# A change to a kernel

A Trainium2 kernel in Tile. Each change is traced through the code before it is run; then its result is given, and at the end why.

## The inputs

From the reference program:

~~~python
D_MODEL = 1024
BATCH = 1
SEQ = 1024
DEPTH = 1
DEC_BATCH = 8
DEC_SEQ = 1
PAST_LEN = 8192
PAGE_SIZE = 128
S5_WIDTH = D_MODEL // 2
S5_GROUP = 16
S5_GROUPS = S5_WIDTH // S5_GROUP
S5_STATE = 64
DT_MIN = 1e-3
DT_MAX = 1e-1
RWKV_HEAD = 64
RWKV_WIDTH = D_MODEL // 2
RWKV_HEADS = RWKV_WIDTH // RWKV_HEAD
W_LORA = 64
A_LORA = 64
G_LORA = 128
N_SHIFT = 3 * RWKV_WIDTH + W_LORA + A_LORA + G_LORA
RWKV_SPLITS = (RWKV_WIDTH, 2 * RWKV_WIDTH, 3 * RWKV_WIDTH, 3 * RWKV_WIDTH + W_LORA, 3 * RWKV_WIDTH + W_LORA + A_LORA)
N_IN = S5_WIDTH + N_SHIFT + 2 * D_MODEL
D_FF = 128 * ((8 * D_MODEL // 3 + 127) // 128)
N_MOD = 9
NORM_EPS = 1e-6
GN_EPS = 64e-5
kernel_name = 'hybrid_s5_rwkv7_macaron_adaln_step'
_first_inputs = setup_inputs
_narrow_inputs = setup_inputs
~~~

The reference program's inputs, by name, type and shape:

~~~text
x_prompt: float32 [1, 1024, 1024]
x_sample: float32 [8, 1, 1024]
c_prompt: float32 [1, 1024]
c_sample: float32 [8, 1024]
state_s5_re: float32 [8, 32, 64]
state_s5_im: float32 [8, 32, 64]
state_wkv: float32 [8, 8, 64, 64]
state_shift: float32 [8, 1792]
w_ada: float32 [1024, 9216]
b_ada: float32 [9216]
g_ffn1: float32 [1024]
g_mix: float32 [1024]
g_ffn2: float32 [1024]
g_final: float32 [1024]
ffn1_w1: float32 [1024, 2816]
ffn1_w3: float32 [1024, 2816]
ffn1_w2: float32 [2816, 1024]
ffn2_w1: float32 [1024, 2816]
ffn2_w3: float32 [1024, 2816]
ffn2_w2: float32 [2816, 1024]
w_in: float32 [1024, 4352]
mu_shift: float32 [1792]
s5_lam_re: float32 [32, 64]
s5_lam_im: float32 [32, 64]
s5_log_dt: float32 [32]
s5_b_re: float32 [32, 64, 16]
s5_b_im: float32 [32, 64, 16]
s5_c_re: float32 [32, 16, 64]
s5_c_im: float32 [32, 16, 64]
s5_d: float32 [512]
s5_glu_v: float32 [512, 1024]
s5_glu_g: float32 [512, 1024]
rwkv_w0: float32 [512]
rwkv_w2: float32 [64, 512]
rwkv_a0: float32 [512]
rwkv_a2: float32 [64, 512]
rwkv_g2: float32 [128, 512]
rwkv_k_k: float32 [512]
rwkv_k_a: float32 [512]
rwkv_r_k: float32 [8, 64]
rwkv_ln_w: float32 [512]
rwkv_ln_b: float32 [512]
rwkv_proj: float32 [512, 1024]
w_out: float32 [1024, 1024]
~~~

## The kernel

This version passes the check below. Parts that the changes do not touch are left out, as marked.

~~~python
import math
from contextlib import ExitStack
from itertools import cycle
import numpy as np
import concourse.bacc as bacc
import concourse.bass as bass
import concourse.tile as tile
from concourse import mybir
from concourse.bass_utils import run_bass_kernel_spmd
F32 = mybir.dt.float32
F32R = mybir.dt.float32r
I32 = mybir.dt.int32
U32 = mybir.dt.uint32
AF = mybir.ActivationFunctionType
ALU = mybir.AluOpType
AX = mybir.AxisListType
PSUM = bass.MemoryType.PSUM
DRAM = bass.MemoryType.DRAM
P = 128
D = 1024
KD = D // P
NP = 1024
NB = 8
T = NP + NB
CH = T // 3
LP = NP - 2 * CH
FF = 2816
NF = FF // P
NORM_EPS = 1e-6
GN_EPS = 64e-5
HS = (slice(0, 64), slice(64, 128))
CF = (("ident", P), ("ones", P), ("bones", P), ("su", 64), ("ui", 64), ("up", P), ("i64", 64))
CF_W = sum(w for _, w in CF)
def host_consts():
# ... lines 35 to 49 left out
    return np.ascontiguousarray(cf)
def cs(c):
    return slice(c * CH, (c + 1) * CH)
class Net:
    def __init__(self, tc, ins, outs, ctx):
        self.tc = tc
        self.nc = tc.nc
        self.i = ins
        self.o = outs
        self.io = {**ins, **outs}
        self.ctx = ctx
        self.n = 0
        self.gates = {}
        self.a = {}
    def nm(self, s):
        self.n += 1
        return f"{s}_{self.n}"
    def pool(self, ctx, name, bufs=1, space=None, side=None):
        kw = dict(name=name, bufs=bufs)
        if space is not None:
            kw["space"] = space
        if space is not DRAM:
            kw["reuse_waits"] = "tile"
        if side is not None:
            kw["side"] = side
        return ctx.enter_context(self.tc.tile_pool(**kw))
    def t(self, pool, shape, tag, dt=F32, bufs=None):
        kw = {} if bufs is None else {"bufs": bufs}
        return pool.tile(list(shape), dt, name=self.nm(tag), tag=tag, **kw)
# ... lines 79 to 97 left out
    def split(self, hi, lo, src):
        nc = self.nc
        nc.scalar.copy(hi, src)
        nc.vector.tensor_sub(lo, src, hi.bitcast(F32))
    def wload(self, *srcs, pool=None):
        nc = self.nc
        wp, (nr, nw) = pool or self.wp
# ... lines 105 to 115 left out
    def wcols(self, w, j, n=P):
        return self.wload(w[:, j * n:(j + 1) * n].rearrange("(k p) f -> p k f", p=P))
    def dense(self, terms, c, cols=None):
        nc = self.nc
        cols = cs(c) if cols is None else cols
        n = cols.stop - cols.start
        pt = self.t(self.pp, [P, n], next(self.banks))
        last = len(terms) - 1
        for q, (wh, wl, xh, xl) in enumerate(terms):
            nc.tensor.matmul(pt, wh, xh[:, cols], start=q == 0, stop=False)
            nc.tensor.matmul(pt, wh, xl[:, cols], start=False, stop=False)
            nc.tensor.matmul(pt, wl, xh[:, cols], start=False, stop=q == last)
        return pt
    def tr(self, out, in_):
        k = in_.shape[0]
        self.nc.tensor.transpose(out, in_, self.ident[:k, :k])
# ... lines 132 to 144 left out
        pt = self.t(self.pp, [P, KD, 9], "mm")
# ... lines 146 to 149 left out
        pt = self.t(self.pp, [P, 104], "mm")
# ... lines 151 to 161 left out
        pt = self.t(self.pp, [P, 512], "ada")
# ... lines 163 to 181 left out
    def norm_params(self, q, ks):
        nc = self.nc
        a = self.a[q]
        n = ks.stop - ks.start
        sc = self.mod[:, 24 * q + 8 + ks.start:24 * q + 8 + ks.stop, :]
        nc.vector.scalar_tensor_tensor(
            a[:, ks, :], sc, 1.0, self.gn[:, 8 * q + ks.start:8 * q + ks.stop].unsqueeze(2).to_broadcast([P, n, 9]),
            op0=ALU.add, op1=ALU.mult)
    def gate_params(self, q, mul):
        nc = self.nc
        if q not in self.gates:
            g = self.gates[q] = self.t(self.cp, [P, 8, 9], f"modG{q}")
            nc.vector.tensor_scalar(g, self.mod[:, 24 * q + 16:24 * q + 24, :], mul, None, op0=ALU.mult)
        return self.gates[q]
    def rsqrt(self, pt, scale, eps_col, pool, floor=None, n=CH, m=P, tmp=None):
        nc = self.nc
        sfx = "" if n == CH else str(n)
# ... lines 199 to 220 left out
        pt = self.t(self.pp, [P, CH], tag)
# ... lines 222 to 247 left out
    def norm_steps(self, h, q, pool, params=True):
        self.a[q] = self.t(self.cp, [P, 8, 9], f"modA{q}")
        if params:
            self.norm_params(q, slice(0, 8))
        rs = {}
        def scale(c, tag):
            rs[c] = self.rstd_chunk(h, c, pool, tag)
        return scale, lambda c, xh, xl: self.norm_apply(h, q, c, rs.pop(c), xh, xl, pool)
    def resid(self, h, hin, pt, g, d, c):
        nc = self.nc
        np_ = LP if c == 2 else CH
        c0 = c * CH
        nc.vector.scalar_tensor_tensor(
            h[d][:, c0:c0 + np_], pt[:, :np_], g[:, d, 0:1], hin[d][:, c0:c0 + np_],
            op0=ALU.mult, op1=ALU.add)
        if c == 2:
            tm = self.t(self.cp, [P, NB], "resid_s", bufs=4)
            nc.vector.tensor_mul(tm, pt[:, LP:], g[:, d, 1:9])
            nc.vector.tensor_add(h[d][:, NP:], tm, hin[d][:, NP:])
    def ffn(self, h, q, w1, w3, w2, xh, xl, gp, groups, hooks=None, wp2=None, wide=None):
        nc = self.nc
        def hidden(a1, a3, gh, gl, c):
            p1 = self.dense([(a1[0][:, k], a1[1][:, k], xh[k], xl[k]) for k in range(KD)], c)
            p3 = self.dense([(a3[0][:, k], a3[1][:, k], xh[k], xl[k]) for k in range(KD)], c)
            s = self.t(gp, [P, CH], "silu", bufs=2)
            nc.scalar.activation(s, p1, AF.Silu)
            nc.vector.tensor_mul(s, s, p3)
            self.split(gh[:, cs(c)], gl[:, cs(c)], s)
            if hooks is not None:
                next(hooks, None)
        def out(b, gt, c):
            g = self.gate_params(q, 0.5)
            for d in range(KD):
                ds_ = slice(d * P, (d + 1) * P)
                p2 = self.dense([(b[e][0][:, ds_], b[e][1][:, ds_], *gt[e]) for e in range(len(gt))], c)
                self.resid(h, h, p2, g, d, c)
        tiles = lambda: [self.t(gp, [P, T], tg, F32R, bufs=3) for tg in ("gh", "gl")]
        load2 = lambda fs: [self.wload(w2[f * P:(f + 1) * P, :], pool=wp2) for f in fs]
        for fs in groups:
            aw, gt, b = {}, {}, None
            for step in wide or ("H.0", "H.1", "O0", "O1", "O2"):
                if callable(step):
                    step()
                elif step[0] == "O":
                    b = b or load2(fs)
                    out(b, [gt[e] for e in range(len(fs))], int(step[1]))
                else:
                    cc, e = step[1:].split(".")
                    for e in (range(len(fs)) if e == "*" else (int(e),)):
                        if e not in aw:
                            aw[e] = self.wcols(w1, fs[e]), self.wcols(w3, fs[e])
                            gt[e] = tiles()
                        for c in (range(3) if cc == "" else (int(cc),)):
                            hidden(*aw[e], *gt[e], c)
# ... lines 302 to 393 left out
    def cmul(self, ore, oim, are, aim, bre, bim, t1, eng=None):
        e = eng or self.nc.vector
        e.tensor_mul(ore, are, bre)
        e.tensor_mul(t1, aim, bim)
        e.tensor_sub(ore, ore, t1)
        e.tensor_mul(oim, are, bim)
        e.tensor_mul(t1, aim, bre)
        e.tensor_add(oim, oim, t1)
# ... lines 402 to 417 left out
        pt = self.t(self.pp, [P, 3, 16], "ada")
# ... lines 419 to 530 left out
    def s5_quarter(self, qd, X, Xs, us, Z, h0, zs, dbc, pool, tag):
# ... lines 532 to 553 left out
        S = self.t(pool, [P, 4, 2, 144], "q_S")
        for gp in range(4):
# ... lines 556 to 561 left out
        R = self.t(pool, [P, 4, 2, P], "q_R")
# ... lines 563 to 571 left out
        for gp in range(4):
# ... lines 573 to 575 left out
        H = self.t(pool, [P, 4, 2, P + 1], "q_H")
# ... lines 577 to 621 left out
    def s5_mix(self, X, usT, zout, pool, tag="mm"):
        nc, v, i = self.nc, self.nc.vector, self.i
        self.s5_fin = self.t(pool, [P, 2, 16], "s5_fin", bufs=1)
        self.s5_xs = self.t(pool, [P, 2, NB, 16], "s5_xs", bufs=1)
        dbc = self.t(pool, [P, 512], "s5_dbc", bufs=1)
        nc.scalar.dma_start(dbc, i["s5_d"].rearrange("(o c) -> o c", o=1).to_broadcast([P, 512]))
        h0 = self.t(pool, [P, 2, NB, 16], "s5_h0", bufs=1)
        for z, nm in enumerate(("state_s5_re", "state_s5_im")):
            hr = self.t(pool, [P, P], "s5_hr", bufs=1)
            nc.scalar.dma_start(hr, i[nm].rearrange("b (gp g2) n -> (b gp) (g2 n)", g2=2))
            pt = self.t(self.pp, [P, P], tag)
            self.tr(pt, hr)
            v.tensor_copy(h0[:, z].rearrange("p b g -> p (b g)"), pt)
        Xs = self.t(pool, [16, 8, 8, 16], "s5_Xs", bufs=1)
        nc.gpsimd.memset(Xs, 0.0)
        us2 = self.t(pool, [P, 4, 16], "s5_us2", bufs=1)
        v.memset(us2, 0.0)
        pt = self.t(self.pp, [NB, 512], tag)
        for ct in range(4):
            self.tr(pt[:, ct * P:(ct + 1) * P], usT[:, ct, :])
        us = self.t(pool, [16, 2, 512], "s5_us", bufs=1)
        v.tensor_copy(us[0:NB, 0, :], pt)
        v.tensor_copy(us2[:, :, 8:16], usT)
        pt = self.t(self.pp, [16, 512], tag)
        for ct in range(4):
            self.tr(pt[:, ct * P:(ct + 1) * P], us2[:, ct, :])
        v.tensor_copy(us[:, 1, :], pt)
        zs = self.t(pool, [NB, 512], "s5_zs", bufs=1)
        Z = self.t(pool, [P, 8, 512], "s5_Z", bufs=1)
        for qd in range(4):
            self.s5_quarter(qd, X, Xs, us, Z, h0, zs, dbc, pool, tag)
        for ct in range(4):
            z = self.t(pool, [P, T], "s5_z", bufs=1)
            for hf in range(2):
                pt = self.t(self.pp, [P, 4, P], tag)
                for q in range(4):
                    self.tr(pt[:, q, :], Z[:, hf * 4 + q, ct * P:(ct + 1) * P])
                nc.scalar.copy(z[:, 0:NP].rearrange("p (q t) -> p t q", t=8)[:, hf * 4:hf * 4 + 4, :], pt)
            pt = self.t(self.pp, [P, NB], tag)
            self.tr(pt, zs[:, ct * P:(ct + 1) * P])
            v.tensor_copy(z[:, NP:], pt)
            zout(ct, z)
        for z, (a, b) in enumerate((("s5_re_prompt", "s5_re_sample"), ("s5_im_prompt", "s5_im_sample"))):
            pt = self.t(self.pp, [P, 2, P], tag)
            self.tr(pt[:16, 0, :], self.s5_fin[:, z, :])
            self.tr(pt[:, 1, :], self.s5_xs[:, z].rearrange("p b g -> p (b g)"))
            so = self.t(pool, [P, 2, P], "s5_so", bufs=1)
            v.tensor_copy(so[:16, 0, :], pt[:16, 0, :])
            v.tensor_copy(so[:, 1, :], pt[:, 1, :])
            nc.sync.dma_start(self.o[a].rearrange("o (gp g2) n -> (o gp) (g2 n)", g2=2), so[:16, 0, :])
            nc.sync.dma_start(self.o[b].rearrange("b (gp g2) n -> (b gp) (g2 n)", g2=2), so[:, 1, :])
    def rw_init(self, rows, keep, tag):
        nc, v, i = self.nc, self.nc.vector, self.i
        for q, nm in enumerate(("rwkv_w0", "rwkv_a0", "rwkv_k_k", "rwkv_k_a", "rwkv_ln_w", "rwkv_ln_b")):
            nc.sync.dma_start(rows[4 * q:4 * q + 4, :], i[nm].rearrange("(p c) -> p c", c=P))
        nc.sync.dma_start(rows[24:28, :], i["rwkv_r_k"].rearrange("(p h) c -> p (h c)", h=2))
        pt = self.t(self.pp, [P, 28], tag)
        self.tr(pt, rows)
        vec = self.t(keep, [P, 32], "rw_vec")
        v.tensor_copy(vec[:, 0:28], pt)
        v.tensor_scalar(vec[:, 28:32], vec[:, 12:16], -1.0, 1.0, op0=ALU.mult, op1=ALU.add)
        self.rv = {n: vec[:, 4 * q:4 * q + 4] for q, n in
                   enumerate(("w0", "a0", "kk", "ka", "lnw", "lnb", "rk", "ka1"))}
        wa2 = self.t(keep, [P, 2, 512], "rw_wa2")
        nc.gpsimd.memset(wa2, 0.0)
        nc.sync.dma_start(wa2[0:64, 0, :], i["rwkv_w2"])
        nc.sync.dma_start(wa2[64:128, 1, :], i["rwkv_a2"])
        g2 = self.t(keep, [P, 512], "rw_g2")
        nc.sync.dma_start(g2, i["rwkv_g2"])
        self.wa2, self.g2w = wa2, g2
    def rw_clear(self, pool):
        nc = self.nc
        zero = self.t(pool, [64, 4, 64], "kf", bufs=2)
        nc.gpsimd.memset(zero, 0.0)
        for tri in self.sInv:
            for x in tri[1:]:
                for h in range(2):
                    nc.sync.dma_start(self.inv_half(x, h), zero)
    def rw_lora(self, wad, gd):
        nc = self.nc
        nc.scalar.activation(wad[0:64, :], wad[0:64, :], AF.Tanh)
        nc.scalar.activation(gd, gd, AF.Sigmoid)
        self.wad, self.sgd = wad, gd
    @staticmethod
    def inv_half(x, h):
        return x.rearrange("(j h r) -> j h r", j=4, h=2)[:, h, 0:4096].rearrange("j (p c) -> p j c", c=64)
    @staticmethod
    def inv_diag(x):
        return x.rearrange("(q r) -> q r", r=1040)[:, 0:1024].rearrange("q (t s) -> q t s", s=64)[:, :, 0:16]
# ... lines 711 to 713 left out
        nc.scalar.activation(sw, sw, AF.Tanh, scale=0.5 * math.exp(-0.5))
# ... lines 715 to 726 left out
    def rw_part(n):
        pp, qd = divmod(n, 8)
        return slice(128 * qd, 128 * qd + 128), [(2 * pp + a, slice(128 * a, 128 * a + 128)) for a in range(2)]
    def rw_prep(self, n, pool):
# ... lines 731 to 733 left out
        new = lambda tag, bufs=1: self.t(pool, [P, 256], tag, bufs=bufs)
# ... lines 735 to 737 left out
        pt = self.t(self.pp, [P, 2, 256], "sv")
# ... lines 739 to 749 left out
        c3 = lambda x: x.rearrange("p (c t) -> p c t", t=64)
        def scan(dst):
            def f(e, r):
                v.memset(dst[:, :, 0:1], 1.0)
                v.tensor_mul(dst[:, :, 1:65], c3(e), c3(r))
                for c in range(4):
                    v.tensor_tensor_scan(dst[:, c, 1:65], dst[:, c, 1:65], zero, 1.0, op0=ALU.mult, op1=ALU.add)
            return f
# ... lines 758 to 771 left out
    def rw_solve(self, n, q, pool):
        nc, v, gp = self.nc, self.nc.vector, self.nc.gpsimd
        qd = n % 8
        tok, pairs = self.rw_part(n)
        opp = HS[::-1]
# ... lines 777 to 780 left out
        R = self.t(pool, [P, 4, 2, 64], "R", bufs=2)
        W = self.t(pool, [P, 4, 2, 2, 64], "W", bufs=3)
# ... lines 783 to 806 left out
        for h, (hs, op, pm) in enumerate(zip(HS, opp, pms)):
            nc.scalar.copy(At[hs], pm[hs, :, 0])
            v.tensor_mul(W[op, :, 0, h], pm[op, :, 0], mk(self.k["su"][op], 64))
            v.tensor_mul(W[:, :, 1, h], pm[:, :, 1], mk(self.k["ui"], P))
        Au = []
        sA, sX, sY = self.sInv[n % 2]
        for h, hs in enumerate(HS):
            nc.sync.dma_start(self.inv_half(sA, h), At[hs])
        qa = self.t(pool, [32, 16, 16], "qa")
# ... lines 816 to 828 left out
        X, Y = (self.t(pool, [P, 4, 64], tag, bufs=2) for tag in ("Xs", "Ys"))
        for z, (dr, t) in enumerate(((sX, X), (sY, Y))):
            nc.sync.dma_start(self.inv_diag(dr), qx[:, z])
            for h, hs in enumerate(HS):
                nc.sync.dma_start(t[hs], self.inv_half(dr, h))
        for z in range(2):
            au = self.t(pool, [P, 4, 64], f"Au{z}")
            gp.tensor_mul(au, At, mk(self.k["up"][:, 64 * z:64 * z + 64], P))
            Au.append(au)
        return dict(W=W, rs=rs, bk=bk, Au=Au, X=X, Y=Y, r=r, dT=dT)
    def rw_quad(self, n, q, sv, pool):
        nc, v = self.nc, self.nc.vector
        tok, pairs = self.rw_part(n)
        opp = HS[::-1]
        vv = self.t(pool, [P, 256], "vq", bufs=2)
        for p, ts in pairs:
            nc.sync.dma_start(vv[:, ts], self.mix_src(p, 2, tok))
        vx = self.t(pool, [P, 5, 64], "vx", bufs=2)
        nc.gpsimd.memset(vx[HS[0], 0], 0.0)
        nc.gpsimd.memset(vx[HS[1], 4], 0.0)
        vxf = vx.rearrange("p c t -> p (c t)")
        for p, ts in pairs:
            nc.sync.dma_start(vxf[HS[0], 64 + ts.start:64 + ts.stop], self.mix_src(p, 2, tok)[HS[0]])
            nc.sync.dma_start(vxf[HS[1], ts], self.mix_src(p, 2, tok)[HS[1]])
        pk = self.t(self.pp, [P, 4, P], "qd")
        for j in range(4):
            self.tr(pk[:, j], sv["bk"][:, j])
        WS = self.t(pool, [P, 4, P], "WS", bufs=2)
        nc.scalar.copy(WS, pk)
        pv = self.t(self.pp, [P, 4, P], "qd")
        for j in range(4):
            self.tr(pv[:, j], vxf[:, 64 * j:64 * j + P])
        SUV = self.t(pool, [P, 4, 2, 2, 64], "SUV", bufs=2)
        for h, (hs, op) in enumerate(zip(HS, opp)):
            nc.scalar.copy(SUV[op, :, h], pv[op, :, hs].unsqueeze(2).to_broadcast([64, 4, 2, 64]))
        rk = self.t(pool, [P, 256], "rk")
        for p, ts in pairs:
            v.scalar_tensor_tensor(rk[:, ts], sv["r"][:, ts], self.rv["rk"][:, p:p + 1], q["kp"][:, ts],
                                   op0=ALU.mult, op1=ALU.mult)
        pb = self.t(self.pp, [P, 256], "qd")
        nc.tensor.matmul(pb, self.k["bones"], rk, start=True, stop=True)
        bon = self.t(pool, [P, 256], "bon", bufs=2)
        v.tensor_mul(bon, pb, vv)
        X, Y = sv["X"], sv["Y"]
        i64 = self.k["i64"].unsqueeze(1).to_broadcast([P, 4, 64])
        def prod(l, r, to=HS):
            pt = self.t(self.pp, [P, 4, 64], "qd")
            for j in range(4):
                for hs, t in zip(HS, to):
                    nc.tensor.matmul(pt[t, j], l[hs, j], r[hs, j], start=True, stop=True)
            return pt
        for z in range(2):
            Pm = self.t(pool, [P, 4, 64], "Pm")
            v.tensor_add(Pm, prod(sv["Au"][z], X), i64)
            if z == 0:
                X2 = self.t(pool, [P, 4, 64], "X2")
                nc.scalar.copy(X2, prod(Y, Pm))
                X = X2
            Y2 = self.t(pool, [P, 4, 64], f"Y{z}", bufs=1 + z)
            nc.scalar.copy(Y2, prod(Pm, Y, opp if z else HS))
            Y = Y2
        return dict(W=sv["W"], WS=WS, rs=sv["rs"], Y=Y, SUV=SUV, dT=sv["dT"], bon=bon)
    def rw_chain(self, m, nxt, pool):
        nc, v = self.nc, self.nc.vector
        py = self.t(self.pp, [P, 2, 4, 64], "y")
        pc = self.t(self.pp, [P, 4, 2, 64], "ch")
        mm = nc.tensor.matmul
        SUV, W, WS, Y, rs = (m[x] for x in ("SUV", "W", "WS", "Y", "rs"))
        hh = list(zip(range(2), HS, HS[::-1]))
        for c in range(2):
            px, pu, ps = (pc[:, (3 * c + k) % 4] for k in range(3))
            js = ((0, c), (1, 2 + c))
            both = lambda x: x.rearrange("p (a c) t -> p c a t", a=2)[:, c]
            for a, j in js:
                for h, hs, op in hh:
                    mm(px[op, a], W[:, j, 0, h], SUV[:, j, h, 0], start=True, stop=True)
            x0 = self.t(pool, [P, 2, 64], "x0", bufs=2)
            nc.scalar.copy(x0, px)
            for a, j in js:
                for h, hs, op in hh:
                    mm(pu[hs, a], Y[op, j], x0[op, a], start=True, stop=True)
            v.tensor_copy(both(SUV[HS[0], :, 0, 1]), pu[HS[0]])
            nc.scalar.copy(both(SUV[HS[1], :, 1, 1]), pu[HS[1]])
            for a, j in js:
                for h, hs, op in hh:
                    mm(ps[hs, a], WS[:, j, hs], SUV[:, j, h, 1], start=True, stop=True)
            for a, j in js:
                for h, hs, op in hh:
                    dst = SUV[hs, j + 1, h, 0] if c == 0 else nxt(a, h, hs)
                    v.scalar_tensor_tensor(dst, SUV[hs, j, h, 0], m["dT"][hs, a, c:c + 1], ps[hs, a],
                                           op0=ALU.mult, op1=ALU.add)
            for a, j in js:
                for h, hs, op in hh:
                    mm(py[hs, 0, j], W[:, j, 1, h], SUV[:, j, h, 1], start=True, stop=False)
                for h, hs, op in hh:
                    mm(py[hs, 0, j], rs[hs, j], SUV[hs, j, h, 0], start=False, stop=True)
        return py
    def rw_tail(self, n, py, bon, pool):
# ... lines 927 to 938 left out
        v.tensor_mul(y, y, bc(self.rsqrt(s2, 1.0 / 64, 1, pool, n=4)))
        pt, pg = (py[:, z].rearrange("p j t -> p (j t)") for z in (1, 0))
        for j in range(4):
            for hs in HS:
                nc.tensor.matmul(py[hs, 1, j], y[hs, j], self.ident[hs, hs], start=True, stop=True)
        o = self.t(pool, [P, 256], "t_o", bufs=2)
        for p, ts in pairs:
            v.tensor_scalar(o[:, ts], pt[:, ts], self.rv["lnw"][:, p:p + 1], self.rv["lnb"][:, p:p + 1],
                            op0=ALU.mult, op1=ALU.add)
        v.tensor_add(o, o, bon)
        for p, ts in pairs:
            nc.tensor.matmul(pg[:, ts], self.g2w[:, p * P:(p + 1) * P], self.sgd[:, tok], start=True, stop=True)
        v.tensor_mul(o, o, pg)
        for p, ts in pairs:
            nc.sync.dma_start(self.sO[p][:, tok], o[:, ts])
    def rw_run(self, pool):
        nc, v = self.nc, self.nc.vector
        q, sv, mq = {}, {}, {}
        def quad(n):
            mq[n] = self.rw_quad(n, q.pop(n), sv.pop(n), pool)
            if n % 8 == 0:
                for h, hs in enumerate(HS):
                    for a in range(2):
                        v.memset(mq[n]["SUV"][hs, 2 * a, h, 0], 0.0)
        for s in range(-5, 16):
            if s + 1 == 0:
                quad(0)
            if s >= 0:
                if s < 15:
                    quad(s + 1)
                if s % 8 < 7:
                    nxt = lambda a, h, hs: mq[s + 1]["SUV"][hs, 2 * a, h, 0]
                else:
                    so = self.t(pool, [P, 2, 64], "So", bufs=2)
                    nxt = lambda a, h, hs: so[hs, a]
                py = self.rw_chain(mq[s], nxt, pool)
                last = mq[s]["dT"][:, :, 2:3]
                self.rw_tail(s, py, mq.pop(s)["bon"], pool)
                if s % 8 == 7:
                    v.tensor_mul(so, so, last.to_broadcast([P, 2, 64]))
                    pt = self.t(self.pp, [P, 2, 64], "ch")
                    for hs in HS:
                        for a in range(2):
                            nc.tensor.matmul(pt[hs, a], so[hs, a], self.ident[hs, hs], start=True, stop=True)
                    so = self.t(pool, [P, 2, 64], "So", bufs=2)
                    v.tensor_copy(so, pt)
                    for a, (p, _) in enumerate(self.rw_part(s)[1]):
                        nc.sync.dma_start(self.o["wkv_prompt"][0, 2 * p:2 * p + 2].rearrange("h i j -> (h i) j"), so[:, a])
            if 0 <= s + 3 < 16:
                sv[s + 3] = self.rw_solve(s + 3, q[s + 3], pool)
            if s + 5 < 16:
                q[s + 5] = self.rw_prep(s + 5, pool)
    def rw_sample_vectors(self, pool, tag="sv"):
        nc, v = self.nc, self.nc.vector
        smp = slice(NP, T)
# ... lines 994 to 999 left out
        for w, dst in enumerate((r, kf, vv)):
# ... lines 1001 to 1003 left out
        pt = ps([P, 2, 4, NB])
# ... lines 1005 to 1032 left out
    def rw_sample(self, pool, keep, tag="mm"):
# ... lines 1034 to 1041 left out
        S = []
# ... lines 1043 to 1054 left out
        for ib in range(2):
# ... lines 1056 to 1067 left out
            v.tensor_add(si, si, x)
            for ih, hs in enumerate(HS):
                c0 = 2048 * ih + 1024 * ib
                nc.sync.dma_start(st("wkv_sample")[:, c0:c0 + 1024], si[hs].rearrange("p i j -> p (i j)"))
            v.tensor_mul(x, si, row(4))
            v.reduce_sum(yr[:, i16], x, axis=AX.X)
        sy = self.sS.rearrange("r c -> (r c)")[0:4096].rearrange("(r c) -> r c", c=64)
        for ih, hs in enumerate(HS):
            nc.sync.dma_start(sy[:, 32 * ih:32 * ih + 32], yr[hs])
        yo = self.t(pool, [32, P], "smo", bufs=1)
        nc.sync.dma_start(yo, sy.rearrange("(r h) c -> r (h c)", h=2))
        pt = ps([P, 32])
# ... lines 1080 to 1083 left out
        pt = ps([P, NB, 4])
        nc.tensor.matmul(fl(pt), self.k["bones"], fl(tmp), start=True, stop=True)
        v.tensor_mul(bon, pt, vv)
        pt = ps([P, NB, 4])
        nc.tensor.matmul(fl(pt), self.k["bones"], fl(y), start=True, stop=True)
        v.scalar_tensor_tensor(y, pt, -1.0 / 64, y, op0=ALU.mult, op1=ALU.add)
        v.tensor_mul(tmp, y, y)
        pt = ps([P, 32])
# ... lines 1092 to 1096 left out
        pt = ps([P, 4, NB])
# ... lines 1098 to 1103 left out
    def mix_init(self, pool, sp):
        nc, v, i = self.nc, self.nc.vector, self.i
        mu = self.t(pool, [P, 14], "mu")
        shT = self.t(pool, [P, 14, NB], "shT")
        last = self.t(pool, [P, 14, 9], "last")
        self.mu, self.shT, self.last = mu, shT, last
        self.edge = self.t(pool, [P, 14], "edge")
        rows = self.t(sp, [14, P], "mu_rows")
        nc.scalar.dma_start(rows, i["mu_shift"].rearrange("(j c) -> j c", c=P))
        sh = self.t(sp, [NB * 14, P], "sh_rows")
        nc.scalar.dma_start(sh, i["state_shift"].rearrange("b (j c) -> (b j) c", c=P))
        pt = self.t(self.pp, [P, (NB + 1) * 14], "ada")
        self.tr(pt[:, 0:14 * NB], sh)
        self.tr(pt[:, 14 * NB:], rows)
        v.tensor_copy(mu, pt[:, 14 * NB:])
        v.tensor_copy(shT, pt[:, 0:14 * NB].rearrange("p (b j) -> p j b", j=14))
    def rwkv_tiles(self, js, xh, xl, pool, dst=None, after=None):
        nc, v = self.nc, self.nc.vector
        ws = [self.wcols(self.i["w_in"], 4 + j) for j in js]
        for c in range(3):
            for j, w in zip(js, ws):
                pt = self.dense([(w[0][:, k], w[1][:, k], xh[k], xl[k]) for k in range(KD)], c)
                cur = self.t(pool, [P, CH + 1], "gate")
                if c == 0:
                    v.memset(cur[:, 0:1], 0.0)
                else:
                    v.tensor_copy(cur[:, 0:1], self.edge[:, j:j + 1])
                nc.scalar.copy(cur[:, 1:], pt)
                if c < 2:
                    v.tensor_copy(self.edge[:, j:j + 1], cur[:, CH:])
                to = (dst or {}).get(j)
                d = self.t(pool, [P, CH + 1], "gate")[:, 0:CH] if to is None else to[:, cs(c)]
                n = LP if c == 2 else CH
                v.tensor_sub(d[:, 0:n], cur[:, 0:n], cur[:, 1:n + 1])
                if c == 2:
                    v.tensor_sub(d[:, LP:], self.shT[:, j, :], cur[:, LP + 1:])
                    v.tensor_copy(self.last[:, j, :], cur[:, LP:])
                v.scalar_tensor_tensor(d, d, self.mu[:, j:j + 1], cur[:, 1:], op0=ALU.mult, op1=ALU.add)
                if to is None:
                    nc.sync.dma_start(self.sMix[j][:, cs(c)], d)
            if after is not None:
                after(c)
    def shift_out(self, pool):
        nc = self.nc
        for j in range(0, 14, 2):
            so = self.t(pool, [P, CH + 1], "gate")[0:9, 0:256]
            pt = self.t(self.pp, [9, 2, P], "mm")
            for q in range(2):
                self.tr(pt[:, q, :], self.last[:, j + q, :])
            nc.scalar.copy(so.rearrange("b (j c) -> b j c", c=P), pt)
            nc.sync.dma_start(self.o["shift_prompt"][:, j * P:(j + 2) * P], so[0:1])
            nc.sync.dma_start(self.o["shift_sample"][:, j * P:(j + 2) * P], so[1:9])
    def s5_in(self, xh, xl, X, usT, pool):
        nc, v = self.nc, self.nc.vector
        ws = []
        for q in range(4):
            src = self.i["w_in"][q * 256:(q + 1) * 256, 0:512].rearrange("(k p) f -> p k f", p=P)
            hi, lo = self.wload(src)
            ws += [(hi[:, 0], lo[:, 0]), (hi[:, 1], lo[:, 1])]
        def proj(cols):
            pt = self.t(self.pp, [P, 512], "mm")
            for k in range(KD):
                a, b = xh[k][:, cols], xl[k][:, cols]
                nc.tensor.matmul(pt, a, ws[k][0], start=k == 0, stop=False)
                nc.tensor.matmul(pt, a, ws[k][1], start=False, stop=False)
                nc.tensor.matmul(pt, b, ws[k][0], start=False, stop=k == KD - 1)
            return pt
        for s in range(8):
            pt = proj(slice(s, NP, 8))
            nc.scalar.copy(X[:, :, s, :], pt.rearrange("p (g c) -> p g c", c=16))
        pt = proj(slice(T - P, T))
        us = self.t(pool, [P, 512], "s5_us", bufs=1)
        v.tensor_copy(us, pt)
        pq = self.t(self.pp, [P, 4, P], "mm")
        for ct in range(4):
            self.tr(pq[:, ct, :], us[:, ct * P:(ct + 1) * P])
        v.tensor_copy(usT, pq[:, :, P - NB:])
    def gate_tiles(self, js, xh, xl, pool, after=None):
        nc = self.nc
        ws = [self.wcols(self.i["w_in"], 18 + j) for j in js]
        for c in range(3):
            for j, w in zip(js, ws):
                pt = self.dense([(w[0][:, k], w[1][:, k], xh[k], xl[k]) for k in range(KD)], c)
                g = self.t(pool, [P, CH + 1], "gate")[:, 0:CH]
                nc.scalar.activation(g, pt, AF.Sigmoid)
                nc.sync.dma_start(self.sGate[j][:, cs(c)], g)
            if after is not None:
                after(c)
    def glu_tile(self, d, z, pool, pool2=None):
        nc, v = self.nc, self.nc.vector
        col = lambda nm: self.i[nm][:, d * P:(d + 1) * P].rearrange("(k p) f -> p k f", p=P)
        hi, lo = self.wload(col("s5_glu_v"), col("s5_glu_g"))
        for c in range(3):
            pg = self.dense([(hi[:, 4 + k], lo[:, 4 + k], *z[k]) for k in range(4)], c)
            sg = self.t(pool, [P, CH + 1], "gate")[:, 0:CH]
            with self.tc.high_priority(offset=30000):
                nc.scalar.activation(sg, pg, AF.Sigmoid)
            pv = self.dense([(hi[:, k], lo[:, k], *z[k]) for k in range(4)], c)
            ga = self.t(pool2 or pool, [P, CH + 1], "gate")[:, 0:CH]
            nc.sync.dma_start(ga, self.sGate[d][:, cs(c)])
            with self.tc.high_priority(offset=30000):
                v.tensor_mul(sg, sg, pv)
            (nc.gpsimd if pool2 else v).tensor_mul(sg, sg, ga)
            (nc.gpsimd if pool2 else nc.sync).dma_start(self.sMs[d][:, cs(c)], sg)
    def merge(self, h, o, mtile, pools, wp2, before, after):
        nc, v = self.nc, self.nc.vector
        g = self.gate_params(1, 1.0)
        for grp in range(4):
            ms = []
            ds2 = (2 * grp, 2 * grp + 1)
            for d in ds2:
                hi, lo = self.wload(self.i["rwkv_proj"][:, d * P:(d + 1) * P].rearrange("(k p) f -> p k f", p=P))
                mh, ml = mtile(d), mtile(d)
                for c in range(3):
                    gb, m5 = (self.t(pool, [P, CH + 1], "gate")[:, 0:CH] for pool in pools)
                    nc.sync.dma_start(gb, self.sGate[8 + d][:, cs(c)])
                    nc.sync.dma_start(m5, self.sMs[d][:, cs(c)])
                    pt = self.dense([(hi[:, k], lo[:, k], *o[k]) for k in range(4)], c)
                    v.tensor_mul(gb, gb, pt)
                    v.tensor_add(gb, gb, m5)
                    self.split(mh[:, cs(c)], ml[:, cs(c)], gb)
                ms.append((mh, ml))
                if grp == 0 and d == 0:
                    before()
            b = [self.wload(self.i["w_out"][d * P:(d + 1) * P, :], pool=wp2) for d in ds2]
            for c in range(3):
                for d in range(KD):
                    ds_ = slice(d * P, (d + 1) * P)
                    p2 = self.dense([(b[e][0][:, ds_], b[e][1][:, ds_], *ms[e]) for e in range(2)], c)
                    self.resid(h, h, p2, g, d, c)
                if grp == 3:
                    after(c)
class PsumTags:
    def __init__(self, net, ctx, name, bufs):
        self.pool = net.pool(ctx, name, 1, PSUM)
        self.bufs = bufs
    def tile(self, shape, dt, name=None, tag=None):
        return self.pool.tile(shape, dt, name=name, tag=tag, bufs=self.bufs[tag])
def hybrid_step(tc, ins, outs):
    with ExitStack() as ctx:
        N = Net(tc, ins, outs, ctx)
        nc = tc.nc
        N.consts()
        N.dp = N.pool(ctx, "scratch", 1, DRAM)
        N.sMix = [N.t(N.dp, [P, T], f"sMix{j}") for j in range(12)]
        N.sGate = [N.t(N.dp, [P, T], f"sGate{j}") for j in range(16)]
        N.sMs = [N.t(N.dp, [P, T], f"sMs{j}") for j in range(8)]
        N.sInv = [[N.t(N.dp, [32 * 1040], f"sInv{j}{z}") for z in range(3)] for j in range(2)]
        N.sS = N.t(N.dp, [64, 384], "sS")
# ... lines 1253 to 1256 left out
        def xtiles(side):
            return [N.t(xp, [P, T], f"x{side}", F32R, bufs=8) for _ in range(8)]
        s1, bg, nm = ExitStack(), ExitStack(), ExitStack()
        N.wp = N.pool(s1, "w1"), (2, 3)
        N.banks = cycle(["mm"])
        N.pp = PsumTags(N, s1, "pp1", {"mm": 6, "ada": 2})
        hp = N.pool(s1, "h1")
        h = [N.t(hp, [P, T], f"h{k}") for k in range(KD)]
        ml = N.pool(ctx, "mixv", side="right")
        adap = N.pool(bg, "ada", 6, side="right")
        xh, xl = xtiles("a"), xtiles("b")
        lp, np_ = N.pool(nm, "ld", 1, side="right"), N.pool(nm, "nm1", side="right")
        gp = N.pool(s1, "g1")
        w123 = lambda n: [ins[f"ffn{n}_w{j}"] for j in (1, 3, 2)]
        groups = [(f, f + 1) for f in range(0, NF, 2)]
        N.ada_init(lp)
        N.load_x(h, 0, lp)
        scale, apply = N.norm_steps(h, 0, np_, params=False)
        for hf in range(2):
            for _ in N.ada_steps([hf * 512, 1024 + hf * 512], adap):
                pass
            N.norm_params(0, slice(4 * hf, 4 * hf + 4))
            if hf == 0:
                scale(0, "mm")
                N.load_x(h, 1, lp)
        def chunk(c):
            def f():
                if c == 2:
                    N.load_x(h, 2, lp)
                scale(c, "mm")
                apply(c, xh, xl)
            return f
        def background():
            for _ in range(3):
                yield
            for q, _ in enumerate(N.ada_steps([2048, 2560], adap)):
                if q % 3 == 2:
                    yield
            for r in range(3):
                yield from N.ada_steps([3072 + 2048 * r + 512 * q for q in range(4)], adap)
            N.mix_init(ml, s5p)
            yield from N.s5_prep(s5p)
        hooks = background()
        apply(0, xh, xl)
        N.ffn(h, 0, *w123(1), xh, xl, gp, groups[:1], hooks, wide=(
            "H0.0", chunk(1), "H1.0", chunk(2), "H2.0", "H.1", "O0", "O1", "O2"))
        nm.close()
        s5p = N.pool(bg, "s5p", side="right")
        N.ffn(h, 0, *w123(1), xh, xl, gp, groups[1:-1], hooks)
        for _ in hooks:
            pass
        bg.close()
        s2 = ExitStack()
        mp = N.pool(s2, "mix", 4, side="right")
        w2 = N.pool(s2, "w2", side="right"), (1, 2)
        scale, apply = N.norm_steps(h, 1, N.pool(s1, "nm2"))
        N.ffn(h, 0, *w123(1), xh, xl, gp, groups[-1:], wide=(
            "H.*", "O0", "O1", lambda: scale(0, "ada"), "O2", lambda: apply(0, xh, xl), lambda: scale(1, "ada")))
        N.mix_src = lambda p, w, tok: N.sMix[w * 4 + p][:, tok]
        N.wp = w2
        def late(c):
            if c == 0:
                apply(1, xh, xl)
                scale(2, "ada")
            elif c == 1:
                apply(2, xh, xl)
                for k in range(KD):
                    nc.sync.dma_start(sH[k], h[k])
        N.rwkv_tiles((4, 0), xh, xl, mp, after=late)
        s1.close()
        wl = N.pool(s2, "lora", side="right")
        wad = N.t(wl, [P, T], "wad")
        gd = N.t(wl, [P, T], "gd")
        with ExitStack() as st:
            N.pp = PsumTags(N, st, "pp2", {"mm": 4, "s5": 4})
            with ExitStack() as s5:
                sp = N.pool(s5, "s5")
                X = N.t(sp, [P, 32, 8, 16], "s5_X")
                usT = N.t(sp, [P, 4, NB], "s5_usT")
                with ExitStack() as s5w:
                    N.wp = N.pool(s5w, "w5"), (2, 5)
                    N.rwkv_tiles((12, 13), xh, xl, mp, {12: wad, 13: gd})
                    N.rw_lora(wad, gd)
                    N.rw_init(N.t(mp, [P, CH + 1], "gate")[0:28, 0:P], wl, "mm")
                    N.s5_in(xh, xl, X, usT, N.pool(s5w, "s5i"))
                    N.wp = w2
                N.s5_mix(X, usT, lambda ct, z: nc.sync.dma_start(sZ[ct], z), N.pool(s5, "s5m"), "s5")
            for q in (8, 5, 1, 9, 6, 2, 10):
                N.rwkv_tiles((q,), xh, xl, mp)
        sp = ExitStack()
        N.pp = PsumTags(N, sp, "pp3", {"mm": 2, "sv": 2, "qd": 2, "ch": 1, "y": 1})
        with ExitStack() as st:
            rp = N.pool(st, "rw")
            N.rw_clear(rp)
            mark = tc.tile_snap_priority()
            for q in (7, 3, 11):
                N.rwkv_tiles((q,), xh, xl, mp)
            with tc.high_priority(offset=tc.tile_snap_priority() - mark + 10000):
                N.rw_run(rp)
        for j in range(14):
            N.gate_tiles((j,), xh, xl, mp)
            if j == 1:
                N.shift_out(mp)
        def reload(tiles, src, c):
            for k in range(4):
                raw = N.t(mp, [P, CH + 1], "gate")[:, 0:CH]
                nc.sync.dma_start(raw, src[k][:, cs(c)])
                N.split(tiles[2 * k][:, cs(c)], tiles[2 * k + 1][:, cs(c)], raw)
        def reload_z(c):
            with tc.high_priority(offset=30000):
                reload(xh, sZ, c)
        N.banks = cycle(["mm", "sv", "mm", "qd"])
        N.gate_tiles((14, 15), xh, xl, mp, reload_z)
        z, o = (list(zip(x[0::2], x[1::2])) for x in (xh, xl))
        for d in range(2):
            N.glu_tile(d, z, mp)
        sp.close()
        N.banks = cycle(["mm"])
        N.pp = PsumTags(N, ctx, "pp4", {"mm": 7, "sm": 1})
        mg = N.pool(s2, "mg", 4, side="right")
        for c in range(2):
            reload(xl, sO, c)
        with ExitStack() as st:
            N.rw_sample_vectors(wl, "sm")
            N.rw_sample(N.pool(st, "sm", side="right"), wl, "sm")
        for d in range(2, KD):
            N.glu_tile(d, z, mp, mg)
        reload(xl, sO, 2)
        w3 = N.pool(ctx, "w3"), (1, 2)
        hp = N.pool(ctx, "h3")
        h = [N.t(hp, [P, T], f"h3{k}") for k in range(KD)]
        load_h = lambda: [nc.sync.dma_start(h[k], sH[k]) for k in range(KD)]
        with ExitStack() as nm:
            scale, apply = N.norm_steps(h, 2, N.pool(nm, "nm3"))
            with ExitStack() as st:
                m3 = N.pool(st, "m3", 4)
                mt = lambda d: N.t(xp, [P, T], "xa", F32R, bufs=8) if d < 6 else N.t(m3, [P, T], "m3", F32R)
                N.merge(h, o, mt, (mp, mg), w3, load_h, lambda c: scale(0, "sm") if c == 1 else None)
            s2.close()
            xh, xl = xtiles("b"), xtiles("a")
            apply(0, xh, xl)
            scale(1, "sm")
            N.wp = N.pool(ctx, "wF2", side="right"), (2, 4)
            N.ffn(h, 2, *w123(2), xh, xl, N.pool(nm, "g20"), groups[:1], wp2=w3, wide=(
                "H0.*", lambda: apply(1, xh, xl), lambda: scale(2, "sm"), "H1.*", lambda: apply(2, xh, xl), "H2.*",
                "O0", "O1", "O2"))
        gp = N.pool(ctx, "g2")
        N.ffn(h, 2, *w123(2), xh, xl, gp, groups[1:-1], wp2=w3)
        fp = N.pool(ctx, "fin")
        gf = N.t(fp, [P, D], "gf")
        nc.sync.dma_start(gf, ins["g_final"].rearrange("(o c) -> o c", o=1).to_broadcast([P, D]))
        fin = lambda c: lambda: N.final_out(h, c, fp, gf)
        N.ffn(h, 2, *w123(2), xh, xl, gp, groups[-1:], wp2=w3, wide=(
            "H0.*", "H1.*", "O0", "H2.0", fin(0), "H2.1", "O1", fin(1), "O2", fin(2)))
_OUTS = (
    ("y_prompt", (1, NP, D)), ("y_sample", (NB, 1, D)),
    ("s5_re_prompt", (1, 32, 64)), ("s5_im_prompt", (1, 32, 64)),
    ("wkv_prompt", (1, 8, 64, 64)), ("shift_prompt", (1, 1792)),
    ("s5_re_sample", (NB, 32, 64)), ("s5_im_sample", (NB, 32, 64)),
    ("wkv_sample", (NB, 8, 64, 64)), ("shift_sample", (NB, 1792)),
)
def kernel(**inputs):
    arrays = {n: np.ascontiguousarray(a) for n, a in inputs.items()}
    arrays["k_cf"] = host_consts()
    nc = bacc.Bacc("TRN2", target_bir_lowering=False, num_devices=1)
    ins = {n: nc.dram_tensor(n, a.shape, mybir.dt.from_np(a.dtype), kind="ExternalInput").ap()
           for n, a in arrays.items()}
    outs = {n: nc.dram_tensor(n, s, F32, kind="ExternalOutput").ap() for n, s in _OUTS}
    with tile.TileContext(nc) as tc:
        hybrid_step(tc, ins, outs)
    res = run_bass_kernel_spmd(nc, [arrays], core_ids=[0])
    r = res.results[0]
    return tuple(np.asarray(r[n]) for n, _ in _OUTS)
~~~

## The check

Each version is built for the chip and then run in the instruction-level simulator with its race detector on. The run must end, and the outputs must be finite and agree with the reference within bounds. A version can fail by a data race, a semaphore race, a deadlock, NaN or inf, wrong values, a read of memory that it has not written, or a refusal by the build. The simulator fills memory that was never written with NaN and refuses most reads of bytes that still belong to an earlier tile. Tile gives a tile its slot at its first write; tiles of one tag take their slots in the order in which the code first writes them, while other ready work may be reordered; a deadlock over slots is found when the kernel is built.

## Change 1, to the kernel above

~~~diff
--- before.py
+++ after.py
@@ -1117,36 +1117,37 @@
         self.tr(pt[:, 14 * NB:], rows)
         v.tensor_copy(mu, pt[:, 14 * NB:])
         v.tensor_copy(shT, pt[:, 0:14 * NB].rearrange("p (b j) -> p j b", j=14))
-    def rwkv_tiles(self, js, xh, xl, pool, dst=None, after=None):
+    def rwkv_tiles(self, js, xh, xl, pool, dst=None, after=None, offset=0):
         nc, v = self.nc, self.nc.vector
         ws = [self.wcols(self.i["w_in"], 4 + j) for j in js]
         for c in range(3):
             for j, w in zip(js, ws):
                 pt = self.dense([(w[0][:, k], w[1][:, k], xh[k], xl[k]) for k in range(KD)], c)
-                cur = self.t(pool, [P, CH + 1], "gate")
-                if c == 0:
-                    v.memset(cur[:, 0:1], 0.0)
-                else:
-                    v.tensor_copy(cur[:, 0:1], self.edge[:, j:j + 1])
-                nc.scalar.copy(cur[:, 1:], pt)
-                if c < 2:
-                    v.tensor_copy(self.edge[:, j:j + 1], cur[:, CH:])
-                to = (dst or {}).get(j)
-                d = self.t(pool, [P, CH + 1], "gate")[:, 0:CH] if to is None else to[:, cs(c)]
-                n = LP if c == 2 else CH
-                v.tensor_sub(d[:, 0:n], cur[:, 0:n], cur[:, 1:n + 1])
-                if c == 2:
-                    v.tensor_sub(d[:, LP:], self.shT[:, j, :], cur[:, LP + 1:])
-                    v.tensor_copy(self.last[:, j, :], cur[:, LP:])
-                v.scalar_tensor_tensor(d, d, self.mu[:, j:j + 1], cur[:, 1:], op0=ALU.mult, op1=ALU.add)
-                if to is None:
-                    nc.sync.dma_start(self.sMix[j][:, cs(c)], d)
+                with self.tc.high_priority(offset=offset):
+                    cur = self.t(pool, [P, CH + 1], "gate")
+                    if c == 0:
+                        v.memset(cur[:, 0:1], 0.0)
+                    else:
+                        v.tensor_copy(cur[:, 0:1], self.edge[:, j:j + 1])
+                    nc.scalar.copy(cur[:, 1:], pt)
+                    if c < 2:
+                        v.tensor_copy(self.edge[:, j:j + 1], cur[:, CH:])
+                    to = (dst or {}).get(j)
+                    d = self.t(pool, [P, CH + 1], "gate")[:, 0:CH] if to is None else to[:, cs(c)]
+                    n = LP if c == 2 else CH
+                    v.tensor_sub(d[:, 0:n], cur[:, 0:n], cur[:, 1:n + 1])
+                    if c == 2:
+                        v.tensor_sub(d[:, LP:], self.shT[:, j, :], cur[:, LP + 1:])
+                        v.tensor_copy(self.last[:, j, :], cur[:, LP:])
+                    v.scalar_tensor_tensor(d, d, self.mu[:, j:j + 1], cur[:, 1:], op0=ALU.mult, op1=ALU.add)
+                    if to is None:
+                        nc.sync.dma_start(self.sMix[j][:, cs(c)], d)
             if after is not None:
                 after(c)
     def shift_out(self, pool):
         nc = self.nc
         for j in range(0, 14, 2):
-            so = self.t(pool, [P, CH + 1], "gate")[0:9, 0:256]
+            so = self.t(pool, [P, CH], "silu", bufs=2)[0:9, 0:256]
             pt = self.t(self.pp, [9, 2, P], "mm")
             for q in range(2):
                 self.tr(pt[:, q, :], self.last[:, j + q, :])
@@ -1196,13 +1197,11 @@
         for c in range(3):
             pg = self.dense([(hi[:, 4 + k], lo[:, 4 + k], *z[k]) for k in range(4)], c)
             sg = self.t(pool, [P, CH + 1], "gate")[:, 0:CH]
-            with self.tc.high_priority(offset=30000):
-                nc.scalar.activation(sg, pg, AF.Sigmoid)
+            nc.scalar.activation(sg, pg, AF.Sigmoid)
             pv = self.dense([(hi[:, k], lo[:, k], *z[k]) for k in range(4)], c)
             ga = self.t(pool2 or pool, [P, CH + 1], "gate")[:, 0:CH]
             nc.sync.dma_start(ga, self.sGate[d][:, cs(c)])
-            with self.tc.high_priority(offset=30000):
-                v.tensor_mul(sg, sg, pv)
+            v.tensor_mul(sg, sg, pv)
             (nc.gpsimd if pool2 else v).tensor_mul(sg, sg, ga)
             (nc.gpsimd if pool2 else nc.sync).dma_start(self.sMs[d][:, cs(c)], sg)
     def merge(self, h, o, mtile, pools, wp2, before, after):
@@ -1311,7 +1310,7 @@
         w2 = N.pool(s2, "w2", side="right"), (1, 2)
         scale, apply = N.norm_steps(h, 1, N.pool(s1, "nm2"))
         N.ffn(h, 0, *w123(1), xh, xl, gp, groups[-1:], wide=(
-            "H.*", "O0", "O1", lambda: scale(0, "ada"), "O2", lambda: apply(0, xh, xl), lambda: scale(1, "ada")))
+            "H0.*", "H1.*", "O0", lambda: scale(0, "ada"), "H2.0", lambda: apply(0, xh, xl), "H2.1", "O1", lambda: scale(1, "ada"), "O2"))
         N.mix_src = lambda p, w, tok: N.sMix[w * 4 + p][:, tok]
         N.wp = w2
         def late(c):
@@ -1342,7 +1341,7 @@
                     N.wp = w2
                 N.s5_mix(X, usT, lambda ct, z: nc.sync.dma_start(sZ[ct], z), N.pool(s5, "s5m"), "s5")
             for q in (8, 5, 1, 9, 6, 2, 10):
-                N.rwkv_tiles((q,), xh, xl, mp)
+                N.rwkv_tiles((q,), xh, xl, mp, offset=30000)
         sp = ExitStack()
         N.pp = PsumTags(N, sp, "pp3", {"mm": 2, "sv": 2, "qd": 2, "ch": 1, "y": 1})
         with ExitStack() as st:
@@ -1350,13 +1349,11 @@
             N.rw_clear(rp)
             mark = tc.tile_snap_priority()
             for q in (7, 3, 11):
-                N.rwkv_tiles((q,), xh, xl, mp)
+                N.rwkv_tiles((q,), xh, xl, mp, offset=30000)
             with tc.high_priority(offset=tc.tile_snap_priority() - mark + 10000):
                 N.rw_run(rp)
         for j in range(14):
             N.gate_tiles((j,), xh, xl, mp)
-            if j == 1:
-                N.shift_out(mp)
         def reload(tiles, src, c):
             for k in range(4):
                 raw = N.t(mp, [P, CH + 1], "gate")[:, 0:CH]
@@ -1402,6 +1399,7 @@
                 "O0", "O1", "O2"))
         gp = N.pool(ctx, "g2")
         N.ffn(h, 2, *w123(2), xh, xl, gp, groups[1:-1], wp2=w3)
+        N.shift_out(gp)
         fp = N.pool(ctx, "fin")
         gf = N.t(fp, [P, D], "gf")
         nc.sync.dma_start(gf, ins["g_final"].rearrange("(o c) -> o c", o=1).to_broadcast([P, D]))
~~~

### Trace

1. The hunks, in order.
- `rwkv_tiles`: new `offset=0`; the body after `dense` is wrapped in `high_priority(offset=offset)`. Touches tag "gate" in `mp` (4 slots), `self.edge`, `self.last`, `sMix`, PSUM tag "mm".
- `shift_out`: `so` is taken from tag "silu", `[P, CH]`, `bufs=2`, instead of "gate".
- `glu_tile`: two `high_priority(offset=30000)` wrappers are removed around the Sigmoid and `v.tensor_mul(sg, sg, pv)`.
- Last `ffn1` group: the `wide` order changes; touches `xh`, `xl`, `h`, tags "gh"/"gl", "mm", "ada".
- Two `rwkv_tiles` loops get `offset=30000`.
- `shift_out(mp)` leaves the gate loop; `N.shift_out(gp)` is added after the middle `ffn2` groups (pool "g2", PSUM "pp4").

2. The new `wide` order, run by hand. CH = 1032/3 = 344, LP = 1024 − 688 = 336, last group fs = (20, 21).
- "H0.*": `step[1:].split(".")` gives cc="0", e="*". For e = 0, 1 it loads w1/w3, allocates `gt[e]`, and runs `hidden` on chunk 0, reading `xh[k][:, 0:344]` and `xl[k][:, 0:344]`.
- "H1.*": `e not in aw` is false; chunk 1, columns 344:688.
- "O0": `load2`, then `resid` writes `h[d][:, 0:344]` for d = 0..7. Chunk 0 of `h` is final.
- `scale(0, "ada")`: rstd of chunk 0.
- "H2.0": e=0, reads x columns 688:1032.
- `apply(0, xh, xl)`: the chunk 0 rewrite of x for norm 1.
- "H2.1": e=1, chunk 2. Then "O1", `scale(1, "ada")`, "O2".

3. Does `apply(0)` overwrite x that a later `hidden` still needs? After it the only remaining reader is "H2.1", with `cols = cs(c)` = 688:1032. Both chunk 0 readers are in "H0.*", earlier in program order, and Tile orders the write after them. The body of `norm_apply` is left out. The printed first group, `"H0.0", chunk(1), "H1.0"`, and `late`, which calls `apply(1, xh, xl)` after the chunk 0 matmuls, pass the chunk index and interleave chunk by chunk. A write beyond `cs(c)` is not shown by any printed line.

4. Is every gh/gl range written before `out` reads it? "O0" reads chunk 0 of `gt[0]`, `gt[1]`, written by "H0.*". "O1" needs "H1.*", earlier. "O2" needs "H2.0" and "H2.1", both earlier. `scale(1)` follows "O1", so `h[:, 344:688]` is final. `scale(2)` and `apply(1)` sit in `late`, after "O2". `rs[0]` is popped by `apply(0)` before `scale(1)` fills `rs[1]`, so one entry is live at a time.

5. Weight slots. `N.wp = N.pool(s1, "w1"), (2, 3)`. The meaning of `nr, nw` lies in the left-out body of `wload`. This call has no `wp2`, so `load2` calls `wload(..., pool=None)` and `pool or self.wp` selects "w1". The printed pairs elsewhere give a reading of the second number as live weight slots:
- `s5_in` holds four loads at once under `(2, 5)`.
- `ffn2` with "H0.*" holds four w1/w3 loads under `(2, 4)`, with w2 sent apart to `w3`, `(1, 2)`, for its two loads.
- `rwkv_tiles((4, 0))` holds two under `(1, 2)`.
All three fit "nw ≥ loads live at once". The first number, 1 or 2, is below the four loads of `s5_in` and reads as a staging count.

6. Old order against 3 slots. "H.*" has cc="", so for e=0 it loads w1[20], w3[20] and runs c = 0, 1, 2 before e=1 loads. Loads L1, L2 take two slots and L3 the third. L4 waits for L1, whose last reader is e=0, chunk 2, which needs nothing from L4. The w2 loads L5, L6 then take L2's and L3's slots. At most two loads must be live together, which agrees with the constant 3.

7. New order against 3 slots. "H0.*" issues L1 = w1[20], L2 = w3[20], L3 = w1[21], L4 = w3[21]. L1 and L2 are read again in "H1.*" and last in "H2.0". L3 and L4 are last read in "H2.1". "O0" adds L5, L6, read up to "O2". In program order six loads are live between "O0" and "H2.0". L4 has no slot until L1 is released after "H2.0". Can reordering of ready work free it? Tiles of one tag are first written in code order. `N.banks = cycle(["mm"])`, so every `dense` takes a "mm" tile. The sequence is p1, p3 for (e0,c0), then p1, p3 for (e1,c0). That fourth tile is first written by `nc.tensor.matmul(pt, wh, xh[:, cols], start=q == 0, ...)` with `wh` from L4. The "mm" tiles of (e0,c1) and of "H2.0" come later in code, so their first writes come after it. Cycle: L4 needs the slot of L1; L1 is released after the "H2.0" matmuls; those follow the (e1,c0) p3 tile in tag order; that tile needs L4. No schedule breaks it.

8. The finding survives other groupings. If each load's hi and lo share a tile or use two tags of 3 slots, the count per tag is the same four, then six. If four somehow fitted, L5 and L6 in "O0" would need slots of L1 and L2, whose last readers ("H2.0") write "mm" tiles after those of "O0", which need L5 and L6. That is a second cycle of the same kind. Only a count of six or more avoids both, and "w1" prints (2, 3).

9. `shift_out(gp)`. `self.last` comes from `ml = N.pool(ctx, "mixv", ...)`, open to the end. All 14 columns j are written at c == 2 by the calls (4,0), (12,13), (8,5,1,9,6,2,10), (7,3,11). `so` matches `self.t(gp, [P, CH], "silu", bufs=2)` in shape and bufs, and `[0:9, 0:256]` fits in 344 columns. `pt` `[9, 2, P]` fp32 is 1 KiB under "mm" in "pp4". ScalarE copies PSUM to SBUF, a legal pair, and both DMAs read only `so[0:1]`, `so[1:9]`, which that copy wrote. Seven trips alternate two slots, each released after its DMAs. No space is added.

10. Priorities. `high_priority` alters scheduling order only; dependencies on `edge` (read into `cur[:, 0:1]`, then rewritten from `cur[:, CH:]`) come from tile access history. `cur` and `d` hold 2 of 4 "gate" slots. In `glu_tile`, `sg` and `ga` hold two, and `pg` is consumed before `pv` is needed. The removed wrappers carried no waits. Values are unchanged by these hunks.

11. Weighing. Steps 3, 4, 9 and 10 close. Steps 7 and 8 give a slot cycle on pool "w1" that holds on every schedule and would be met at build, before any simulation. The reservation is that the role of `(2, 3)` is inferred from the printed pairs, as `wload` is left out. The forecast is a deadlock over weight slots in the last `ffn1` group.

Verdict before the run: it deadlocks (chance of passing: 5 in 100).

### Result

The version deadlocked.

~~~text
DeadlockException: Deadlock detected!
Tile wh_1310_8556 (needed by I-8559, InstTensorCopy from kernel.py::100) is waiting for a slot of tag 'wh' of pool 'w1' (bufs=3); all of that tag's slots are held by wh_1296_8481, wh_1299_8487, wh_1307_8550.
Tile wr_1326_8734 (needed by I-8737, InstDMACopy from kernel.py::113) is waiting for a slot of tag 'wr' of pool 'w1' (bufs=2); all of that tag's slots are held by wr_1309_8555, wr_1323_8728.
Tile wr_1632_10951 (needed by I-10954, InstDMACopy from kernel.py::113) is waiting for a slot of tag 'wr' of pool 'w2' (bufs=1); all of that tag's slots are held by wr_1620_10845.
Tile wh_1621_10846 (needed by I-10849, InstTensorCopy from kernel.py::100) is waiting for a slot of tag 'wh' of pool 'w2' (bufs=2); all of that tag's slots are held by wh_1400_9169, wh_1403_9175.
If the tiles on a line above must be live at the same time, raise bufs= for their tag or give some of them another tag.
  line 1423, in kernel: with tile.TileContext(nc) as tc:
~~~

## Trying a fix

Steps 7 and 8 of the trace found this: wh_1296_8481, wh_1299_8487 and wh_1307_8550 are L1 to L3 in the three "wh" slots of "w1", and wh_1310_8556 is L4. The repair needs three live loads at most: e=0 finished first, and L5, L6 elsewhere.

~~~diff
--- before.py
+++ after.py
@@ -1310,6 +1310,6 @@
         w2 = N.pool(s2, "w2", side="right"), (1, 2)
         scale, apply = N.norm_steps(h, 1, N.pool(s1, "nm2"))
-        N.ffn(h, 0, *w123(1), xh, xl, gp, groups[-1:], wide=(
-            "H0.*", "H1.*", "O0", lambda: scale(0, "ada"), "H2.0", lambda: apply(0, xh, xl), "H2.1", "O1", lambda: scale(1, "ada"), "O2"))
+        N.ffn(h, 0, *w123(1), xh, xl, gp, groups[-1:], wp2=w2, wide=(
+            "H.0", "H0.1", "H1.1", "O0", lambda: scale(0, "ada"), "H2.1", lambda: apply(0, xh, xl), "O1", lambda: scale(1, "ada"), "O2"))
         N.mix_src = lambda p, w, tok: N.sMix[w * 4 + p][:, tok]
         N.wp = w2
~~~

"H.0" ends the reads of L1 and L2, so L4 gets a slot of "w1". L5 and L6 fill the two "wh" slots of "w2", idle until `rwkv_tiles((4, 0))`, whose weights follow "O2". "O0" still precedes the last hidden chunk, and no pool or slot is added. The remaining risk is a fault that the deadlock hid, in the raised priorities or the moved `shift_out`, or in the left-out body of `wload`; it weighs little. Chance of passing: 86 in 100.

The patched version passed the check.

The pass confirms that the new order and `wp2=w2` cure the slot deadlock, with "O0" still before the last hidden chunk; the patched version was not run on a chip. It gives up "H2.0" after "O0" and `apply(0, xh, xl)` before "H2.1", and the weight loads of `rwkv_tiles((4, 0))` now wait for slots of "w2" that the `ffn` loads hold up to "O2". The priority hunks passed with it, not alone.

## Why change 1 failed

The deciding rule is the builder's: tiles of one tag are first written in code order. The last readers of L1 write "mm" tiles that come in the code after the "mm" tile whose matmuls need L4, so they cannot be moved ahead of it to free the slot. Weights held by such readers have to fit `bufs` together with the later load. Before the change, "H.*" ran all three chunks of e=0 before e=1 loaded, and both finished before "O0", so two live loads at a time were enough.

On a chip. The build stops while the instructions are being ordered, so no program exists and nothing reaches a chip.

The trace in hindsight. Step 7 decided it, and step 8 showed why the two w2 loads needed room as well. Step 5 inferred `(2, 3)` from printed pairs, as `wload` is left out; the message settles it, with three slots for 'wh' and two for the staging tag 'wr'. Step 3 rested on the left-out `norm_apply`, and its early `apply(0, xh, xl)` was not run: the patched version places it after "H2.1". The forecast of steps 9 and 10 held in the patched version, which keeps `shift_out(gp)` and the priority changes and passed with them, though none was tested alone.

To carry over. When a loop nest is reordered so that weights are reused across later chunks, count the loads whose last reader is still ahead at each point and compare that count with `bufs` of their tag in the pool they actually come from. A count above `bufs` deadlocks when no reader that would free a slot can be moved ahead of the waiting load's own readers, as when both write tiles of one tag; otherwise ready work may be reordered and free the slot.
